# A change to a kernel

A Trainium2 kernel in raw Bass. Each change is traced through the code before it is run; then its result is given, and at the end why.

## The inputs

From the reference program:

~~~python
D_MODEL = 1024
BATCH = 1
SEQ = 512
DEPTH = 1
GRID_W = 64
CTX_LEN = 256
N_MIXERS = 2
N_A_LAYERS = (DEPTH + N_MIXERS - 1) // N_MIXERS
N_B_LAYERS = DEPTH // N_MIXERS
POOL_WINDOWS = (2, 4, 8, 16)
POOL_GROUPS = 4
POOL_GROUP_DIM = D_MODEL // POOL_GROUPS
NA_HEADS = 16
NA_HEAD_DIM = D_MODEL // NA_HEADS
WIN_H = 8
WIN_W = 16
COL_BAND = 2 * WIN_W
D_FF = 2816
CONV_W = 3
ADA_CHUNKS = 6
EPS = 1e-6
NEG_INF = -1e30
DEPTH_2 = 2
N_GDN_LAYERS = (DEPTH_2 + N_MIXERS - 1) // N_MIXERS
N_GLA_LAYERS = DEPTH_2 // N_MIXERS
CHUNK = 64
CONV_K = 4
GDN_HEADS = 8
GDN_DK = 128
GDN_DV = 256
GDN_KEY = GDN_HEADS * GDN_DK
GDN_VAL = GDN_HEADS * GDN_DV
GDN_QKV = 2 * GDN_KEY + GDN_VAL
GDN_IN = GDN_QKV + GDN_VAL + 2 * GDN_HEADS
GLA_HEADS = 4
GLA_DK = 128
GLA_DV = 256
GLA_KEY = GLA_HEADS * GLA_DK
GLA_VAL = GLA_HEADS * GLA_DV
GLA_RANK = 16
GLA_GATE_NORM = 16.0
GLA_IN = 2 * GLA_KEY + 2 * GLA_VAL + GLA_RANK
DEEP_ALPHA = (2.0 * DEPTH_2) ** 0.25
LN_EPS = 1e-5
RMS_EPS = 1e-6
def setup_inputs(seed=0):
    out = dict(first_inputs(seed))
    for name, value in second_inputs(seed + 1).items():
        if name != "x":
            out[name + "_2"] = value
    return out
def setup_inputs(seed=0):
    import zlib
    import numpy as np
    out = dict(_drawn_inputs(seed))
    spreads = {}
    factors = {'mix_pre_g': 3.259,
     'mix_post_g': 3.391,
     'ffn_pre_g': 2.707,
     'ffn_post_g': 3.387,
     'ffn_conv_b': 6.656,
     'gdn_norm_w_2': 8.0,
     'gla_b_gk_2': 6.773,
     'gla_norm_w_2': 8.0}
    for name, (base, spread) in spreads.items():
        noise = np.random.default_rng([zlib.crc32(name.encode()), seed]).standard_normal(out[name].shape)
        drawn = base * np.exp(spread * noise) if base else spread * noise
        out[name] = __import__('jax').numpy.asarray(drawn.astype(out[name].dtype))
    for name, factor in factors.items():
        out[name] = (out[name] * factor).astype(out[name].dtype)
    return out
~~~

## The kernel

This version passes the check below. Parts that the changes do not touch are left out, as marked.

~~~python
import concourse.bass as bass
from concourse import mybir
from concourse.alu_op_type import AluOpType as ALU
from contextlib import ExitStack
P = 128
T, D = 512, 1024
TT, KD = T // P, D // P
DFF = 2816
FC = DFF // P
POOL_GROUPS, POOL_WINDOWS = 4, (2, 4, 8, 16)
GDIM = D // POOL_GROUPS
BAND = P + 16
H, DK, DV = 8, 128, 256
# ... lines 14 to 45 left out
def build(nc, a, out, debug=None):
# ... lines 47 to 81 left out
    pool_scale_row = at("pool_scale_row", PH, [D])
# ... lines 83 to 91 left out
    pool_w = at("pool_w", PH + 32 * KB, [POOL_GROUPS, GDIM // P, GDIM])
# ... lines 93 to 98 left out
    SH1, SC1, SH2, SC2, PRE1, PRE2 = range(6)
# ... lines 100 to 110 left out
    val = at("val", PH, [TT, H, DV])
    qkt = at("qkt", PH + 32 * KB, [2, H, T])
    attn = at("attn", PH + 64 * KB, [TT, H, P])
    neg = at("neg", PH + 80 * KB, [TT, H, P])
    kdec = at("kdec", PH + 80 * KB, [TT, H, P])
    state = at("state", PH + 96 * KB, [H, DV])
# ... lines 117 to 161 left out
    with ExitStack() as ctx:
        ps = ctx.enter_context(nc.psum_tensor("ps", [P, 8, 512], f32))
        made = {}
        def S(name):
            if name not in made:
                made[name] = ctx.enter_context(nc.semaphore(name))
            return made[name]
# ... lines 169 to 179 left out
        def tok(i):
            return slice(i * P, (i + 1) * P)
# ... lines 182 to 207 left out
        def _(sp):
            def unit(u, src):
                slot, view = src
                sp.dma_start(raw[:, slot, :].rearrange("p (k n) -> p k n", k=view.shape[1]), view)\
# ... lines 212 to 223 left out
            w_lout = a["gla_w_out_2"][0].rearrange("(u k p) n -> u p k n", p=P, k=2)
            def ada_unit(u):
                if u >= ADA_SLOTS:
                    sp.wait_ge(S("ada_used"), u - ADA_SLOTS + 1)
                sp.dma_start(ada[:, u % ADA_SLOTS], ada_v[u // 4, u % 4]).then_inc(ada_full[u % ADA_SLOTS], 16)
            sp.dma_start(rows[0:KD, 0, :], a["c"][0].rearrange("(k n) -> k n", n=P)).then_inc(S("rows_in"), 16)
# ... lines 230 to 235 stand in the diff
            sp.dma_start(pool_w[:, 2:4], a["pool_w"][0][2:4].rearrange("g (k p) n -> p g k n", p=P)).then_inc(S("pool_in"), 16)
            for u in range(8, 12):
                ada_unit(u)
            unit(0, (0, w_up[0, 0]))
            for u in range(12, 20):
                ada_unit(u)
            sp.wait_ge(S("g2_zero"), 1)
            sp.dma_start(g2_acc[0:1, :], a["ada_b"][:, 5 * D:6 * D]).then_inc(S("g2_bias"), 16)
            unit(1, (1, w_up[1, 0]))
            for u in range(20, ADA):
                ada_unit(u)
            with sp.Fori(1, UP // 2) as i:
                for s in range(2):
                    sp.wait_ge(unit_split, i * 2 + s - 1)
                    unit(None, (s, one(w_up[s], i)))
            def stream(first, n, view):
                with sp.Fori(0, n // 2) as i:
                    for s in range(2):
                        sp.wait_ge(unit_split, first + i * 2 + s - 1)
                        unit(None, ((first + s) % 2, one(view, i * 2 + s)))
                if n % 2:
                    sp.wait_ge(unit_split, first + n - 2)
                    unit(None, ((first + n - 1) % 2, view[n - 1]))
            stream(U_DOWN, DOWN, w_down)
            def gin_unit(n):
                sp.wait_ge(unit_split, U_GIN + n - 1)
# ... lines 262 to 264 left out
            sp.wait_ge(S("neg_done"), 8)
            for b in range(4):
                sp.dma_start(row_order(diag_in[b]), diag_block(neg, b)).then_inc(S("diag_moved"), 16)
            sp.wait_ge(S("diag_moved"), 64)
            sp.dma_start(diag[:].rearrange("p r c -> p (r c)"), diag_in.rearrange("b q r c -> (b q) (r c)")).then_inc(S("diag_read"), 16)
            for n in range(8, 13):
                gin_unit(n)
            sp.wait_ge(S("diag_done"), 2 * 30 + 1)
            sp.dma_start(diag_out.rearrange("b q r c -> (b q) (r c)"), diag[:].rearrange("p r c -> p (r c)")).then_inc(S("diag_moved"), 16)
            sp.wait_ge(S("diag_moved"), 80)
            sp.wait_ge(S("tinv_zero"), 1)
            for b in range(4):
                sp.dma_start(diag_block(tinv, b), row_order(diag_out[b])).then_inc(S("diag_read"), 16)
            for n in range(13, 20):
                gin_unit(n)
            sp.wait_ge(S("sv_mm"), (TT - 1) * H)
            for tt in range(TT):
                sp.dma_start(xres[:, tt, :], x_spill[tt * P:(tt + 1) * P, :]).then_inc(S("x_in"), 16)
# ... lines 283 to 286 left out
            with sp.Fori(0, (LIN_V + LIN_GATE) // 2) as i:
                for s in range(2):
                    sp.wait_ge(unit_split, U_LIN + LIN_QK + i * 2 + s - 1)
                    unit(None, ((U_LIN + s) % 2, w_wide[ds(i, 1), s].rearrange("a p k n -> p (a k) n")))
            stream(U_LOUT, LOUT, w_lout)
            for tt in range(TT - 1):
                sp.wait_ge(S("ln2_done"), tt + 1)
                sp.dma_start(out[0, tt * P:(tt + 1) * P, :], xres[:, tt, :]).then_inc(S("out_written"), 16)
            for half in range(2):
                c = slice(half * 512, half * 512 + 512)
                sp.wait_ge(S("ln2_done"), TT + half)
                sp.dma_start(out[0, (TT - 1) * P:TT * P, c], xres[:, TT - 1, c]).then_inc(S("out_written"), 16)
            sp.wait_ge(S("out_written"), 16 * (TT + 1))
        @block.gpsimd
        def _(pool):
            nc.gpsimd.memset(ones[:], 1.0).then_inc(S("prepared"), 1)
            nc.gpsimd.memset(group_rows[:], 0.0).then_inc(S("prepared"), 1)
            nc.gpsimd.memset(one_col[:], 0.0).then_inc(S("prepared"), 1)
            nc.gpsimd.memset(gate_bias[:], 0.0).then_inc(S("prepared"), 1)
            pool.wait_ge(S("prepared"), 4)
            for c in range(4):
# ... lines 308 to 313 stand in the diff
                    part = slice(n, n + UNIT // 4)
                    rest = nc.gpsimd.tensor_tensor(lo[:, part], raw[:, s, part], hi[:, part].bitcast(f32), ALU.subtract)
                rest.then_inc(unit_split, 1)
            def low_pair(i, crossed=False):
                for s in range(2):
                    w = 1 - s if crossed else s
                    low(i * 2 + s, s, wh[:, w, :], wl[:, w, :])
            pool.wait_ge(S("mods_done"), 3)
# ... lines 322 to 341 left out
        def _(act):
# ... lines 343 to 394 left out
            cb = a["ffn_conv_b"][0].rearrange("(k n) -> k n", n=P)
# ... lines 396 to 398 left out
            act.dma_start(rows[nch:2 * nch, 2, :], cb).then_inc(S("rows_in"), 16)
# ... lines 400 to 409 left out
            for tt in range(TT):
                act.wait_ge(S("x_in"), 16 * TT)
# ... lines 412 to 416 left out
            for cb in range(KD):
                act.wait_ge(S("pool_mm"), POOL_GROUPS + cb + 1)
                act.wait_ge(S("cols_done"), 4)
                nc.scalar.activation(pooled[:, cb, :], ps[:, 4 + cb % 4, :], ACT.Copy).then_inc(S("pooled_done"), 1)
            act.wait_ge(S("mods_done"), 2)
            act.wait_ge(S("pooled_done"), KD)
            for cb in range(KD):
                nc.scalar.activation(pooled[:, cb, :], pooled[:, cb, :], ACT.Copy, scale=mod_cols[:, SC1, cb:cb + 1])\
                    .then_inc(S("pooled_done"), 1)
            def norm_square(what, tt):
                act.wait_ge(S("y_mm") if what == "y" else S("x1_done"), tt + 1)
# ... lines 428 to 431 left out
            def norm_scale(tt):
                act.wait_ge(S("inverse_done"), 2 + NORM_ORDER.index(("u", tt)))
                act.wait_ge(S("pool_mm"), POOL_GROUPS + KD)
# ... lines 435 to 463 left out
            act.wait_ge(S("mods_done"), 5)
# ... lines 465 to 473 left out
            act.wait_ge(S("y_mm"), TT)
            row(post2_row[:], a["ffn_post_g"][0], "alog_in")
            def conv_middle(i, s, sub):
                chunk = i * 2 + sub + s * FC
# ... lines 478 to 482 left out
                act.wait_ge(S("cols_done"), 3)
                nc.scalar.activation(conv_out[:, s, sub, :], ps[:, 2 * s + sub, :], ACT.Identity,
                                     scale=conv_taps[:, 0, ds(chunk + 2 * FC, 1)],
                                     bias=conv_taps[:, 1, ds(chunk + 2 * FC, 1)]).then_inc(S("conv_mid"), 1)
# ... lines 487 to 531 left out
            def conv_first(n, sub):
                piece = 2 * n + sub
                if sub == 0:
                    act.wait_ge(S("qkv_half"), n + 1)
                else:
                    act.wait_ge(w_used, U_GIN + n + 1)
                if n >= 9:
                    act.wait_ge(S("v_turned"), 2 * (n - 8))
                act.wait_ge(S("conv_silu"), max(piece - 1, 0))
                act.wait_ge(S("cols_done"), 3)
                ch = (8, 0, 16)[min(n // 4, 2)] + 2 * (n % 4 if n < 8 else n - 8) + sub
                nc.scalar.activation(conv_v[:, sub, :], ps[:, piece_bank(piece), :], ACT.Copy,
                                     scale=gdn_taps[:, 3, ch:ch + 1]).then_inc(S("tap3"), 1)
            def silu(n, sub):
                act.wait_ge(S("qkv_conv"), 2 * n + sub + 1)
                dst = qkt[:, 1 - n // 4, 2 * (n % 4) + sub, :] if n < 8 else conv_v[:, sub, :]
                nc.scalar.activation(dst, conv_v[:, sub, :], ACT.Silu).then_inc(S("conv_silu"), 1)
            def square(n):
                act.wait_ge(S("conv_silu"), 2 * n + 2)
                nc.scalar.activation(squares[:, n], qkt[:, 1 - n // 4, 2 * (n % 4):2 * (n % 4) + 2, :], ACT.Square).then_inc(S("sq_done"), 1)
# ... lines 552 to 554 left out
            def decay(i):
                act.wait_ge(S("dec_diff"), 2 * i + 2)
                nc.scalar.activation(attn[:, i], attn[:, i], ACT.Exp).then_inc(S("dec_exp"), 1)
# ... lines 558 to 567 left out
            conv_first(0, 0)
# ... lines 569 to 576 left out
            conv_first(0, 1)
# ... lines 578 to 580 left out
            conv_first(1, 0)
# ... lines 582 to 586 left out
            def second(n):
                conv_first(n, 1)
                high_gin(n + 2)
                silu(n, 1)
            def first(n):
                conv_first(n, 0)
# ... lines 593 to 623 left out
            conv_first(11, 0)
# ... lines 625 to 628 left out
            conv_first(12, 0)
# ... lines 630 to 633 left out
            conv_first(13, 0)
            silu(13, 0)
            for i in (2, 3):
                prod_copy(i, 5)
            second(13)
            conv_first(14, 0)
            for i in (2, 3):
                prod_copy(i, 6)
            silu(14, 0)
# ... lines 643 to 655 stand in the diff
                first_output(h)
            high_gin(17)
            def new_values(n):
                act.wait_ge(S("sv_mm"), n - H + 1)
                nc.scalar.activation(val[:, n // H, n % H, :], ps[:, 2 + n % 2, 0:DV], ACT.Copy, scale=scal[:, VSC, n // H, n % H:n % H + 1])\
                    .then_inc(S("vn_done"), 1)
            def output_copy(n):
                act.wait_ge(S("o_mm"), n + 1)
                if n // H < TT - 1:
                    act.wait_ge(S("kv_mm"), n + 1)
                nc.scalar.activation(val[:, n // H, n % H, :], ps[:, 4 + n % 2, DV:2 * DV], ACT.Copy).then_inc(S("o_copied"), 1)
            def output_square(n):
                act.wait_ge(S("o_joined"), n - H + 1)
                square_sum(junk_o[:], val[:, n // H, n % H, :], coef[:, 0, n // H, n % H:n % H + 1])
# ... lines 670 to 677 left out
            def output_scale(h):
                act.wait_ge(S("coef_done"), 1)
                for tt in range(TT):
                    sc = nc.scalar.activation(val[:, tt, h, :], val[:, tt, h, :], ACT.Copy, scale=coef[:, 3, tt, h:h + 1])
# ... lines 682 to 788 left out
        def _(v):
# ... lines 790 to 811 left out
            V.tensor_copy(bgk_norm[:], ps[:, 6, KD:KD + LH + DV // P]).then_inc(S("cols_done"), 1)
            V.tensor_copy(conv_taps[:].rearrange("p a n -> p (a n)"), ps[:, 7, 16:16 + 8 * FC]).then_inc(S("cols_done"), 1)
            V.tensor_copy(gdn_taps[:].rearrange("p a n -> p (a n)"), ps[:, 7, 16 + 8 * FC:16 + 8 * FC + P]).then_inc(S("cols_done"), 1)
            v.wait_ge(S("rows_turned"), 1)
            V.tensor_copy(cond_cols[:].rearrange("p a k -> p (a k)"), ps[:, 6, 14:62]).then_inc(S("cols_done"), 1)
            v.wait_ge(S("cols_done"), 4)
            v.wait_ge(S("vec_mm"), 1)
            V.tensor_copy(pool_scale_row[:], bank2(2)).then_inc(S("vec_done"), 1)
            v.wait_ge(S("vec_mm"), 2)
            V.tensor_copy(post1_row[:], bank2(0)).then_inc(S("vec_done"), 1)
            def band_sums():
                for g in range(POOL_GROUPS):
                    v.wait_ge(S("pool_mm"), g + 1)
                    V.tensor_copy(band_sum[:, g, :], ps[:, 4 + g, :]).then_inc(S("cols_done"), 1)
            def ada_sum(j):
                v.wait_ge(S("ada_used"), 4 * j + 4)
                if j >= 2:
                    v.wait_ge(S("mod_mm"), j - 1)
                if j == 2:
                    v.wait_ge(S("post_in"), 32)
                    V.tensor_tensor(ada_part[:, j % 2, :], ps[:, j % 2, :], gate_bias[:, 0:512], ALU.add).then_inc(S("ada_summed"), 1)
                else:
                    if j == 4:
                        v.wait_ge(S("ada_summed"), 4)
                    V.tensor_copy(ada_part[:, j % 2, :], ps[:, j % 2, :]).then_inc(S("ada_summed"), 1)
            def mod_col(j, b, which, gain=None):
                v.wait_ge(S("mod_mm"), j + 1)
                out, bias = mod_cols[:, which, :], cond_cols[:, which, :]
                if gain is None:
# ... lines 841 to 847 stand in the diff
            def add_mixed(tt):
                y = bank2(4 + 2 * (tt % 2))
                V.scalar_tensor_tensor(y, y, stat[:, 1, tt:tt + 1], g1_row[:], ALU.mult, ALU.mult).then_inc(S("scaled"), 1)
                own("scaled")
                V.tensor_tensor(xres[:, tt, :], xres[:, tt, :], y, ALU.add).then_inc(S("x1_done"), 1)
            def turned_out(tt):
# ... lines 854 to 858 left out
            ada_sum(0)
            mod_col(0, 2, SH1)
            def scale_weights(part):
                v.wait_ge(S("pool_in"), 32)
                v.wait_ge(S("vec_done"), 2)
                g = slice(2 * part, 2 * part + 2)
                V.tensor_tensor(pool_w[:, g], pool_w[:, g],
                                pool_scale_row[:].rearrange("p (g n) -> p g n", n=GDIM)[:, g].unsqueeze(2)
                                .broadcast_to([P, 2, GDIM // P, GDIM]), ALU.mult).then_inc(S("cols_done"), 1)
            ada_sum(1)
            mod_col(1, 3, SC1, PRE1)
# ... lines 870 to 882 stand in the diff
            add_mixed(0)
            norm("y", 1)
            add_mixed(1)
            norm("u", 0)
            norm("y", 2)
# ... lines 888 to 896 left out
            ada_sum(4)
# ... lines 898 to 901 left out
            v.wait_ge(S("mods_done"), 5)
# ... lines 903 to 913 left out
            def up_taps(i, s, sub):
                chunk = i * 2 + sub + s * FC
                src, dst = ps[:, 2 * s + sub, :], conv_out[:, s, sub, :]
                v.wait_ge(S("conv_mid"), i * 4 + 2 * s + sub + 1)
                V.scalar_tensor_tensor(dst[:, 1:T], src[:, 0:T - 1], conv_taps[:, 0, ds(chunk, 1)], dst[:, 1:T],
                                       ALU.mult, ALU.add).then_inc(S("conv_left"), 1)
                v.wait_ge(S("conv_left"), i * 4 + 2 * s + sub + 1)
                V.scalar_tensor_tensor(dst[:, 0:T - 1], src[:, 1:T], conv_taps[:, 1, ds(chunk, 1)], dst[:, 0:T - 1],
# ... lines 922 to 964 left out
            V.tensor_tensor(g2_row[:], bank2(6), post2_row[:], ALU.mult).then_inc(S("mods_done"), 1)
            with v.Fori(4, UP // 2 - 1) as i:
                taps_and_product(i)
            v.wait_ge(S("mods_done"), 6)
# ... lines 969 to 993 left out
            def taps(n, sub):
                piece = 2 * n + sub
                src, dst = ps[:, piece_bank(piece), :], conv_v[:, sub, :]
                ch = (8, 0, 16)[min(n // 4, 2)] + 2 * (n % 4 if n < 8 else n - 8) + sub
                v.wait_ge(S("tap3"), piece + 1)
                for j in (1, 2, 3):
                    if j > 1:
                        v.wait_ge(S("tap_mid"), piece * 2 + j - 1)
                    V.scalar_tensor_tensor(dst[:, j:T], src[:, 0:T - j], gdn_taps[:, 3 - j, ch:ch + 1], dst[:, j:T], ALU.mult, ALU.add)\
                        .then_inc(S("qkv_conv") if j == 3 else S("tap_mid"), 1)
# ... lines 1004 to 1051 left out
            def attention(c):
# ... lines 1053 to 1057 left out
                at_.then_inc(S("attn_done"), 1)
            def values(h, half):
# ... lines 1060 to 1062 left out
                V.tensor_tensor(val[:, 2 * half:2 * half + 2, h, :], ps[:, 3, :].rearrange("p (t n) -> p t n", n=DV),
                                scal[:, RKI, 2 * half:2 * half + 2, h:h + 1].broadcast_to([P, 2, DV]), ALU.mult).then_inc(S("val_done"), 1)
# ... lines 1065 to 1083 left out
            def keys_decayed(i):
                v.wait_ge(S("ktok_mm"), i + 1)
                V.tensor_tensor(kdec[:, i], bank2(4 + 2 * (i % 2)).rearrange("p (h n) -> p h n", n=P),
                                scal[:, KDS, i, :].unsqueeze(2).broadcast_to([P, H, P]), ALU.mult).then_inc(S("kdec_done"), 1)
            def solved_first(h, n):
                v.wait_ge(S("u_mm"), h + n)
                b, c = first_home(h)
                V.tensor_tensor(val[:, 0, h:h + n, :], ps[:, b, c.start:c.start + n * DV].rearrange("p (h n) -> p h n", n=DV),
                                scal[:, VSC, 0, h:h + n].unsqueeze(2).broadcast_to([P, n, DV]), ALU.mult).then_inc(S("u_done"), 1)
# ... lines 1093 to 1105 left out
            V.scalar_tensor_tensor(scal[:, GLOG], ba_tmp[:, 3], -1.0, alog_dt[:, 0, :].unsqueeze(1).broadcast_to([P, TT, H]),
                                   ALU.mult, ALU.mult).then_inc(S("glog_done"), 1)
            taps(0, 1)
# ... lines 1109 to 1111 left out
            taps(1, 0)
# ... lines 1113 to 1115 left out
            taps(1, 1)
            dec(2)
            dec(3)
            taps(2, 0)
            dec(4)
            dec(5)
            taps(2, 1)
# ... lines 1123 to 1128 left out
            taps(3, 0)
            negated(0)
            negated(1)
            taps(3, 1)
            negated(2)
            negated(3)
            taps(4, 0)
# ... lines 1136 to 1138 left out
            taps(4, 1)
            negated(5)
            negated(6)
            taps(5, 0)
            negated(7)
            taps(5, 1)
# ... lines 1145 to 1147 left out
            taps(6, 0)
            substitute(26, 22)
            taps(6, 1)
            substitute(21, 18)
            taps(7, 0)
            substitute(17, 14)
            taps(7, 1)
            attention(0)
            substitute(13, 12)
            taps(8, 0)
            substitute(11, 10)
            taps(8, 1)
# ... lines 1160 to 1163 left out
            taps(9, 0)
            substitute(9, 8)
            taps(9, 1)
# ... lines 1167 to 1172 left out
            taps(10, 0)
# ... lines 1174 to 1180 left out
            taps(10, 1)
# ... lines 1182 to 1188 left out
            taps(11, 0)
            taps(11, 1)
# ... lines 1191 to 1196 left out
            taps(12, 0)
            level_6(0)
            level_6(1)
            taps(12, 1)
# ... lines 1201 to 1206 left out
            taps(13, 0)
            taps(13, 1)
# ... lines 1209 to 1214 left out
            taps(14, 0)
            level_6(2)
            level_6(3)
            taps(14, 1)
            keys_decayed(2)
            solved_first(0, 2)
            values(6, 0)
            values(6, 1)
            solved_first(2, 2)
# ... lines 1224 to 1230 stand in the diff
                kv = ps[:, 6 + n % 2, 0:DV]
                if i == 0:
                    V.tensor_copy(state[:, h, :], kv).then_inc(S("s_done"), 1)
                else:
                    V.scalar_tensor_tensor(state[:, h, :], state[:, h, :], scal[:, GL, i, h:h + 1], kv, ALU.mult, ALU.add)\
                        .then_inc(S("s_done"), 1)
            def join_outputs(i, h):
                n = i * H + h
                v.wait_ge(S("o_copied"), n + 1)
                V.scalar_tensor_tensor(val[:, i, h, :], ps[:, 4 + n % 2, 0:DV], scal[:, KEG, i, h:h + 1], val[:, i, h, :], ALU.mult, ALU.add)\
                    .then_inc(S("o_joined"), 1)
            def rest_of(i, h):
                m = (i - 1) * H + h
# ... lines 1244 to 1251 stand in the diff
            new_state(0, 4)
            new_state(0, 5)
            solved_first(7, 1)
            for h in range(6, H):
                new_state(0, h)
            for n in range(H, TT * H + 2):
                if n < TT * H:
                    rest_of(n // H, n % H)
                if n - 2 >= H:
                    i, h = (n - 2) // H, (n - 2) % H
                    if i < TT - 1:
                        new_state(i, h)
# ... lines 1264 to 1279 left out
            def layer_norm(stage, name, summed, banks, split=None, halved=None):
# ... lines 1281 to 1310 left out
                v.wait_ge(S("x_in"), 32 * TT)
# ... lines 1312 to 1333 left out
            V.tensor_tensor(eg2[:].rearrange("p h (t c) -> p (h t) c", c=P), b_chunk[:, :, P - 1:P].broadcast_to([P, LH * TT, P]),
# ... lines 1335 to 1339 left out
            def merge(item):
                mask = (ident[:] if item == 0 else masks[:, item - 1, :]).bitcast(u32).unsqueeze(1).broadcast_to([P, TT, P])
# ... lines 1342 to 1349 left out
            for l in range(LEVELS):
# ... lines 1351 to 1354 left out
                mid = b4[:, :, 0, n - 1:n].broadcast_to([P, LH * T // (2 * n), n])
# ... lines 1356 to 1365 left out
            def gate_weight(j):
                v.wait_ge(S("lv_done"), TT * (LIN_V // 2 + j // 2 + 1))
                V.tensor_tensor(gg[:, :, j, :], gg[:, :, j, :], norm_w2[:].unsqueeze(1).broadcast_to([P, TT, DV]), ALU.mult)\
                    .then_inc(S("lgate_done"), 1)
            def gate_weight_pair(tt):
                v.wait_ge(S("lv_done"), TT * ((LIN_V + LIN_GATE) // 2 - 1) + tt + 1)
                V.tensor_tensor(gg[:, tt, LIN_GATE // 2:LIN_GATE, :], gg[:, tt, LIN_GATE // 2:LIN_GATE, :],
                                norm_w2[:].unsqueeze(1).broadcast_to([P, LIN_GATE // 2, DV]), ALU.mult).then_inc(S("lgate_done"), 1)
# ... lines 1374 to 1409 left out
        def _(pe):
            X = nc.tensor
            def turn(o, x, n=P):
                return X.transpose(o, x, ident[0:n, 0:n])
            def keep_busy(n, b):
                for _ in range(n):
                    X.matmul(ps[:, b, 0:256], ones[:, 0:1].broadcast_to([P, P]), group_rows[:, 0:1].broadcast_to([P, 256]),
# ... lines 1417 to 1425 left out
            def ada_unit(j, n):
                u = 4 * j + n
                pe.wait_ge(ada_full[u % ADA_SLOTS], 16 * (u // ADA_SLOTS + 1))
                if n == 0 and j >= 2:
                    pe.wait_ge(S("ada_summed"), j - 1)
                for b in range(2):
                    k = 2 * n + b
                    for half in range(2):
                        c = 32 * (2 * b + half)
                        mm = X.matmul(ps[c:c + 32, j % 2, :], c_col[:, k:k + 1].broadcast_to([P, 32]),
                                      ada[:, u % ADA_SLOTS, b, half * 512:half * 512 + 512], start=(n == 0), stop=(n == 3))
                mm.then_inc(S("ada_used"), 1)
            def mod_col(j, b, half):
                pe.wait_ge(S("ada_summed"), j + 1)
                for k in range(4):
                    n = 4 * half + k
                    for c in range(0, P, 32):
                        mm = X.matmul(ps[c:c + 32, b, n:n + 1], ada_part[:, j % 2, k * P + c:k * P + c + 32], group_rows[:, half:half + 1],
# ... lines 1444 to 1446 left out
            def mod_row(j, b):
                pe.wait_ge(S("ada_summed"), j + 1)
                for half in range(2):
                    mm = X.matmul(ps[:, b + half, :], group_rows[:, half:half + 1].broadcast_to([P, P]), ada_part[:, j % 2, :], start=True, stop=True)
                mm.then_inc(S("mod_mm"), 1)
            def pool_block(cb):
                if cb >= 4:
                    pe.wait_ge(S("pooled_done"), cb - 3)
                for tt in range(TT):
                    if cb == 0:
                        pe.wait_ge(S("xn_done"), tt + 1)
                    c0, nc_ = band_start(tt), band_cols(tt)
# ... lines 1459 to 1475 stand in the diff
                mm.then_inc(S("turned"), 1)
            def turn_normed(tt):
                pe.wait_ge(S("xn_done"), TT + tt + 1)
                if tt < 2:
                    pe.wait_ge(S("x1_done"), 3 + tt)
# ... lines 1481 to 1484 left out
            for r, b in ((0, 2), (32, 0)):
                for half in range(2):
                    mm = X.matmul(ps[:, b + half, :], ones[r:r + 1, 0:1].broadcast_to([1, P]), vec_rows[r:r + 1, half * 512:half * 512 + 512],
# ... lines 1488 to 1490 left out
            pe.wait_ge(S("cols_done"), 4)
            keep_busy(2, 4)
            pe.wait_ge(S("band_in"), 16)
            for g in range(POOL_GROUPS):
                for tt in range(TT):
                    c0, nc_ = band_start(tt), band_cols(tt)
                    mm = X.matmul(ps[:, 4 + g, c0:c0 + nc_], ones[:, 0:1].broadcast_to([P, P]), pool_band[:, g, tt, 0:nc_],
                                  start=(tt == 0), stop=(tt == TT - 1), skip_group_check=True)
                mm.then_inc(S("pool_mm"), 1)
            pe.wait_ge(S("vec_done"), 2)
            ada_unit(0, 0)
            ada_unit(0, 1)
            pe.wait_ge(S("cols_done"), 8)
            for cb in range(4):
                pool_block(cb)
            ada_unit(0, 2)
            ada_unit(0, 3)
            for cb in range(4, KD):
                pool_block(cb)
            mod_col(0, 2, 0)
            mod_col(0, 2, 1)
            for n in range(4):
                ada_unit(1, n)
            mod_col(1, 3, 0)
# ... lines 1515 to 1528 stand in the diff
            ada_unit(3, 1)
            ada_unit(3, 2)
            ada_unit(3, 3)
            turn_normed(0)
            pe.wait_ge(S("mods_done"), 3)
            mod_col(3, 2, 0)
            ada_unit(4, 0)
            ada_unit(4, 1)
            turn_normed(1)
            mod_col(3, 2, 1)
            ada_unit(4, 2)
            ada_unit(4, 3)
# ... lines 1541 to 1563 left out
            pe.wait_ge(S("mods_done"), 5)
# ... lines 1565 to 1569 left out
            for half in range(2):
                mm = X.matmul(ps[:, 6 + half, :], ones[:, 0:1].broadcast_to([P, P]), g2_acc[:, half * 512:half * 512 + 512], start=True, stop=True)
# ... lines 1572 to 1574 left out
            def down_unit(u0, n, lh, ll, ready, turn_done, banks_read=None, between=None):
# ... lines 1576 to 1582 left out
                for u in range(n - 2):
# ... lines 1584 to 1596 left out
                    elif u == 0 and between:
                        for tt in (0, 2, 1, 3):
                            if tt in between:
                                between[tt]()
# ... lines 1601 to 1671 left out
            def chunk(n, sub, *between, end=()):
                piece = 2 * n + sub
                if sub == 0:
                    pe.wait_ge(unit_split, U_GIN + n + 1)
                reused = piece - 3 if piece < 2 * GIN_QK else piece - 2
                if reused > 0:
                    pe.wait_ge(S("qkv_conv"), reused)
                mm = col_chunk(w_slot(U_GIN + n), sub, ps[:, piece_bank(piece), :],
                               lambda k: [step() for at_k, step in between if at_k == k])
                mm.then_inc(S("qkv_half") if sub == 0 else w_used, 1)
                for step in end:
                    step()
            def sums(n):
# ... lines 1685 to 1692 left out
                for u in range(first, last + 1):
                    j = (u - first) // 2
                    for sub in range(2):
                        c = 2 * (u % 2) + sub
                        mm = X.matmul(ps[32 * c:32 * c + 32, 6, :], one_col[:, 32 - j:64 - j], squares[:, u, sub, :],
                                      start=(j == 0), stop=(u + 2 > last))
                mm.then_inc(S("ss_mm"), 1)
            def turn_sums(n):
                pe.wait_ge(S("sums_copied"), n + 1)
                for tt in range(TT):
                    mm = turn(ps[:, 6, tok(tt)], sum_rows[:, tok(tt)])
                mm.then_inc(S("ss_mm"), 1)
            def gc_row(c):
# ... lines 1706 to 1710 left out
                for h in range(4 * g, 4 * g + 4):
                    mm = X.matmul(ps[:, cell_bank(c), (h % 4) * P:(h % 4 + 1) * P], scal[:, GLOG, i, h:h + 1].broadcast_to([P, P]), tri[:],
                                  start=True, stop=True)
                mm.then_inc(S("gcrow_mm"), 1)
            def keys_keys(c):
# ... lines 1716 to 1721 left out
                for h in range(4 * g, 4 * g + 4):
                    mm = X.matmul(ps[:, cell_bank(8 + c), (h % 4) * P:(h % 4 + 1) * P], qkt[:, 1, h, tok(i)], qkt[:, 1, h, tok(i)],
                                  start=True, stop=True)
                mm.then_inc(S("kk_mm"), 1)
            def keys_queries(c):
# ... lines 1727 to 1729 left out
                else:
                    pe.wait_ge(S("attn_done"), c - 2)
                pe.wait_ge(S("conv_silu"), 4 * g + 12)
                for h in range(4 * g, 4 * g + 4):
                    mm = X.matmul(ps[:, cell_bank(16 + c), (h % 4) * P:(h % 4 + 1) * P], qkt[:, 1, h, tok(i)], qkt[:, 0, h, tok(i)],
                                  start=True, stop=True)
                mm.then_inc(S("kq_mm"), 1)
            def turn_values(h, half):
# ... lines 1738 to 1740 left out
                for tt in (2 * half, 2 * half + 1):
                    for sub in range(2):
                        o = (tt % 2) * DV + sub * P
                        mm = turn(ps[:, 3, o:o + P], conv_v[:, sub, tok(tt)])
# ... lines 1745 to 1747 left out
            def level_first(i, level):
                if level == 5:
                    if i == 0:
                        pe.wait_ge(S("attn_done"), 8)
                    elif i == 1:
                        pe.wait_ge(S("mean_done"), 1 + 2 * TT + TT + 3)
                        pe.wait_ge(S("gc_exp"), 3)
                    else:
                        pe.wait_ge(S("kdec_done"), i - 1)
                n = 4 * (i // 2) + i % 2 + (3 if level == 6 else 1)
                pe.wait_ge(S("yt_done"), n)
                for h in range(H):
                    o = head2(4 + 2 * (i % 2), h)
                    if level == 6:
                        mm = X.matmul(o[64:128, 0:64], neg[0:64, i, h, 64:128], turned_inv[0:64, i % 2, h, 0:64], start=True, stop=True)
                    else:
                        for r in (slice(0, 64), slice(64, 128)):
                            k = slice(r.start, r.start + 32)
                            mm = X.matmul(o[r, 0:32], neg[k, i, h, r], turned_inv[k, i % 2, h, 0:32], start=True, stop=True)
                mm.then_inc(S("p1_mm"), 1)
            def level_second(i, level):
                n = 4 * (i // 2) + i % 2 + (3 if level == 6 else 1)
                pe.wait_ge(S("prod_done"), n)
                for h in range(H):
                    o = head2(4 + 2 * (i % 2), h)
                    if level == 6:
                        mm = X.matmul(o[0:64, 64:128], prods[i % 2][64:128, h, 0:64], tinv[64:128, i, h, 64:128], start=True, stop=True)
                    else:
                        for r in (slice(0, 64), slice(64, 128)):
                            m, n = slice(r.start, r.start + 32), slice(r.start + 32, r.stop)
                            mm = X.matmul(o[m, n], prods[i % 2][r, h, 0:32], tinv[r, i, h, n], start=True, stop=True)
                mm.then_inc(S("yy_mm"), 1)
            def turn_keys_of(i):
                pe.wait_ge(S("y_done"), 4 * (i // 2) + i % 2 + 3)
                for h in range(H):
                    mm = turn(head2(4 + 2 * (i % 2), h), qkt[:, 1, h, tok(i)])
                mm.then_inc(S("ktok_mm"), 1)
            def solve_first(h):
                b, c = first_home(h)
                pe.wait_ge(S("val_done"), 2 * h + 1 if h < H - 1 else 2 * H)
                pe.wait_ge(S("y_done"), 8)
                if 4 <= h < H - 1:
                    pe.wait_ge(S("kdec_done"), 3)
                X.matmul(ps[:, b, c], tinv[:, 0, h, :], val[:, 0, h, :], start=True, stop=True).then_inc(S("u_mm"), 1)
            def do(f, *args):
# ... lines 1793 to 1798 stand in the diff
                pe.wait_ge(S("glog_done"), 1)
                pe.wait_ge(S("masks_in"), 64)
                pe.wait_ge(S("prepared"), 1)
                X.matmul(ps[:, 7, 64:96], tri[:], glog, start=True, stop=True)
                X.matmul(ps[:, 7, 96:128], ones[:, 0:1].broadcast_to([P, P]), glog, start=True, stop=True).then_inc(S("gc_mm"), 1)
            chunk(1, 0, (3, gate_sums))
            chunk(1, 1, (3, do(gc_row, 0)), (6, do(gc_row, 1)))
            chunk(2, 0, (3, do(gc_row, 2)), (6, do(gc_row, 3)))
            chunk(2, 1, (3, do(gc_row, 4)), (4, do(sums, 0)), (6, do(gc_row, 5)), end=[do(turn_sums, 0)])
            chunk(3, 0, (3, do(gc_row, 6)), (6, do(gc_row, 7)))
            chunk(3, 1, (3, do(keys_keys, 0)), (6, do(keys_keys, 1)))
            chunk(4, 0, (3, do(keys_keys, 2)), (6, do(keys_keys, 3)))
            chunk(4, 1, (2, do(sums, 1)), (4, do(keys_keys, 4)), (6, do(turn_sums, 1)))
            chunk(5, 0, (3, do(keys_keys, 5)), (6, do(keys_keys, 6)))
            chunk(5, 1, (3, do(keys_keys, 7)))
            chunk(6, 0)
            chunk(6, 1)
            chunk(7, 0)
            chunk(7, 1)
            chunk(8, 0, (3, do(keys_queries, 0)), (6, do(keys_queries, 1)))
            chunk(8, 1, (3, do(keys_queries, 2)), end=[do(sums, 2)])
            chunk(9, 0, end=[do(turn_values, 0, 0)])
            chunk(9, 1, (3, do(turn_values, 0, 1)), (6, do(turn_sums, 2)), end=[do(keys_queries, 3)])
            chunk(10, 0, (3, do(keys_queries, 4)), (6, do(turn_values, 1, 0)), end=[do(turn_values, 1, 1)])
            chunk(10, 1, (3, do(keys_queries, 5)), (6, do(keys_queries, 6)), end=[do(keys_queries, 7)])
            chunk(11, 0, (6, do(turn_values, 2, 0)), end=[do(turn_values, 2, 1)])
            chunk(11, 1, (4, both(level_first, 0, 5)), end=[both(level_second, 0, 5)])
            chunk(12, 0, (6, do(turn_values, 3, 0)), end=[do(turn_values, 3, 1), both(level_first, 0, 6)])
            chunk(12, 1, (4, both(level_second, 0, 6)), end=[both(turn_keys_of, 0)])
            chunk(13, 0, (7, do(turn_values, 4, 0)), end=[do(turn_values, 4, 1)])
            chunk(13, 1, (4, both(level_first, 2, 5)), end=[both(level_second, 2, 5)])
# ... lines 1830 to 1836 stand in the diff
                    pe.wait_ge(S("qkv_conv"), 2 * (GIN_QK + GIN_V))
                else:
                    pe.wait_ge(S("r_done"), m - 1)
                pe.wait_ge(S("s_done"), m + 1)
                X.matmul(ps[:, m % 2, 0:DV], qkt[:, 1, h, tok(i)], state[:, h, :], start=True, stop=True).then_inc(S("ks_mm"), 1)
            def solve_state(n):
                i, h, m = n // H, n % H, n - H
                pe.wait_ge(S("r_done"), m + 1)
                if m < 2:
                    pe.wait_ge(S("u_done"), 5)
# ... lines 1847 to 1876 stand in the diff
            outputs(0, 4)
            outputs(0, 5)
            solve_first(7)
            for h in range(6, H):
                outputs(0, h)
            for n in range(H, TT * H + 2):
# ... lines 1883 to 1886 left out
                if n - 2 >= H:
                    outputs((n - 2) // H, (n - 2) % H)
            def token_unit(slot, j, midway=None):
                whk = wh[:, slot, :].rearrange("p (k n) -> p k n", n=2 * UC)
                wlk = wl[:, slot, :].rearrange("p (k n) -> p k n", n=2 * UC)
                for tt in range(TT):
# ... lines 1893 to 1896 left out
                    elif j % 2 == 0:
# ... lines 1898 to 1904 left out
                    elif j % 2:
                        mm.then_inc(S("lv_mm"), 1)
            def turn_outputs(h):
# ... lines 1908 to 1910 left out
                for k in range(2):
                    for tt in range(TT):
                        mm = turn(ps[:, 4 + 2 * (h % 2) + k, tok(tt)], val[:, tt, h, k * P:(k + 1) * P])
                mm.then_inc(S("og_turned"), 1)
            pe.wait_ge(S("r_done"), (TT - 1) * H)
            pe.wait_ge(S("vn_done"), (TT - 1) * H)
            for h in range(H):
                u = U_GIN + GIN_QK + GIN_V + h
                pe.wait_ge(unit_split, u + 1)
                for sub in range(2):
# ... lines 1921 to 1923 left out
                    between = (lambda k: turn_outputs(h) if k == KD // 2 else None) if sub == 1 else None
                    col_chunk(w_slot(u), sub, ps[:, p % 4, :], between).then_inc(w_used if sub else S("gate_half"), 1)
# ... lines 1926 to 1928 left out
            down_unit(U_GOUT, GOUT, lambda k, tt: ogt_h[:, k, tok(tt)], lambda k, tt: ogt_l[:, k, tok(tt)],
# ... lines 1930 to 1940 left out
            for h in range(LH):
                X.matmul(ps[:, 4 + h, :], gk_up[:, h * DK:(h + 1) * DK], gk_low[:], start=True, stop=True).then_inc(S("gk_mm"), 1)
# ... lines 1943 to 1956 left out
            for j in range(LIN_V + LIN_GATE):
# ... lines 1958 to 1968 left out
                for h in range(LH):
                    for tt in range(TT):
                        early, late = slice(tt * P, tt * P + 64), slice(tt * P + 64, (tt + 1) * P)
                        if j < LEVELS - 1:
                            for s in range(0, P, 32):
                                b32 = slice(tt * P + s, tt * P + s + 32)
                                mm = X.matmul(ps[s:s + 32, 4 + h, b32], (kg if j == 0 else zg)[:, h, b32], (qg if j == 0 else zg)[:, h, b32],
                                              start=True, stop=True)
                        elif j == LEVELS - 1:
                            for a in (tt * P, tt * P + 64):
                                s = a % P
                                mm = X.matmul(ps[s:s + 32, 4 + h, a + 32:a + 64], zg[:, h, a:a + 32], zg[:, h, a + 32:a + 64], start=True, stop=True)
                        else:
                            mm = X.matmul(ps[0:64, 4 + h, late], zg[:, h, early], zg[:, h, late], start=True, stop=True)
                mm.then_inc(S("lev_mm"), 1)
            for tt in range(TT - 1):
# ... lines 1985 to 1988 left out
                for h in range(LH):
                    n = tt * LH + h
                    X.matmul(ps[:, n // 2, (n % 2) * DV:(n % 2 + 1) * DV], kd_tok[:, h, tt, :], vg[:, tt, h, :], start=True, stop=True)\
# ... lines 1992 to 2058 left out
        for tt in range(TT):
# ... lines 2060 to 2078 left out
~~~

## The check

Each version is built for the chip and then run in the instruction-level simulator with its race detector on. The run must end, and the outputs must be finite and agree with the reference within bounds. A version can fail by a data race, a semaphore race, a deadlock, NaN or inf, wrong values, a read of memory that it has not written, or a refusal by the build. The simulator fills memory that was never written with NaN and refuses most reads of bytes that still belong to an earlier tile. The race detector takes semaphore waits and drains, with what follows from them, as order. Queue order serves between TensorE's matmuls and transposes, except in the row-tile case below; on another engine it does not order a compute instruction's write after an earlier compute instruction's read, whatever the distance. It also counts as data races, when nothing orders them, two engines on one PSUM bank and 32-partition quadrant, reads included; two matmuls from different row tiles of one tiling mode into one bank and quadrant; and two Pool instructions in which different Q7 cores both read or both write the same 16 partitions, the cores being counted from each operand's start partition. A wait on an engine's compute instruction covers its earlier compute instructions. Most reads of SBUF or PSUM bytes last written under another tensor's name are refused, padding included.

## Change 1, to the kernel above

~~~diff
--- before.py
+++ after.py
@@ -230,6 +230,7 @@
             sp.dma_start(ident[:], a["consts"][:, 0:P]).then_inc(S("ident_in"), 16)
             for tt in range(TT):
                 sp.dma_start(xres[:, tt, :], a["x"][0, tt * P:(tt + 1) * P, :]).then_inc(S("x_in"), 16)
+            sp.wait_ge(S("x_in"), 16 * TT)
             for u in range(8):
                 ada_unit(u)
             sp.dma_start(pool_w[:, 0:2], a["pool_w"][0][0:2].rearrange("g (k p) n -> p g k n", p=P)).then_inc(S("pool_in"), 16)
@@ -308,6 +309,10 @@
                 nc.gpsimd.memset(group_rows[32 * c:32 * c + 1, c % 2:c % 2 + 1], 1.0).then_inc(S("prepared"), 1)
             pool.wait_ge(S("prepared"), 8)
             nc.gpsimd.memset(one_col[:, 32:33], 1.0).then_inc(S("prepared"), 1)
+            pool.wait_ge(S("pool_in"), 32)
+            pool.wait_ge(S("vec_done"), 1)
+            nc.gpsimd.tensor_tensor(pool_w[:, 2:4], pool_w[:, 2:4], pool_scale_row[:].rearrange("p (g n) -> p g n", n=GDIM)[:, 2:4].unsqueeze(2)
+                                    .broadcast_to([P, 2, GDIM // P, GDIM]), ALU.mult).then_inc(S("pool_scaled"), 1)
             def low(u, s, hi, lo):
                 pool.wait_ge(hi_done, u + 1)
                 for n in range(0, UNIT, UNIT // 4):
@@ -643,13 +648,13 @@
             second(14)
             conv_first(15, 0)
             silu(15, 0)
-            conv_first(15, 1)
             def first_output(h):
                 act.wait_ge(S("o_mm"), h + 1)
                 square_sum(junk_o[:], ps[:, 4 + h % 2, 0:DV], coef[:, 0, 0, h:h + 1])
                 act.wait_ge(S("kv_mm"), h + 1)
                 nc.scalar.activation(val[:, 0, h, :], ps[:, 4 + h % 2, 0:DV], ACT.Copy).then_inc(S("o_copied"), 1)
             first_output(0)
+            conv_first(15, 1)
             first_output(1)
             silu(15, 1)
             for h in range(2, H):
@@ -841,7 +846,7 @@
                     V.tensor_tensor(out, ps[:, b, 0:KD], bias, ALU.add).then_inc(S("mods_done"), 1)
                 else:
                     V.scalar_tensor_tensor(out, ps[:, b, 0:KD], 1.0, bias, ALU.add, ALU.add).then_inc(S("cols_done"), 1)
-                    v.wait_ge(S("cols_done"), 9 if which == SC1 else 12)
+                    v.wait_ge(S("cols_done"), 9 if which == SC1 else 11)
                     V.tensor_tensor(out, out, cond_cols[:, gain, :], ALU.mult).then_inc(S("mods_done"), 1)
             def norm(what, tt):
                 inv_root(stat[:, 1 if what == "y" else 2, tt:tt + 1], D, EPS, TT + NORM_ORDER.index((what, tt)) + 1)
@@ -870,13 +875,13 @@
             v.wait_ge(S("mods_done"), 2)
             v.wait_ge(S("cols_done"), 8)
             for cb in range(KD):
-                if cb % 4 == 0:
-                    scale_weights(cb // 4)
+                if cb == 0:
+                    scale_weights(0)
                 v.wait_ge(S("pooled_done"), KD + cb + 1)
                 V.scalar_tensor_tensor(pooled[:, cb, :], band_sum[:, cb // 2, :], mod_cols[:, SH1, cb:cb + 1], pooled[:, cb, :],
                                        ALU.mult, ALU.add).then_inc(S("pooled_ready"), 1)
+            ada_sum(2)
             norm("y", 0)
-            ada_sum(2)
             v.wait_ge(S("mod_mm"), 3)
             V.tensor_tensor(g1_row[:], bank2(2), post1_row[:], ALU.mult).then_inc(S("mods_done"), 1)
             v.wait_ge(S("mods_done"), 3)
@@ -1224,7 +1229,6 @@
             taps(15, 0)
             solved_first(4, 2)
             solved_first(6, 1)
-            taps(15, 1)
             def new_state(i, h):
                 n = i * H + h
                 v.wait_ge(S("kv_mm"), n + 1)
@@ -1244,8 +1248,10 @@
                 v.wait_ge(S("ks_mm"), m + 1)
                 V.scalar_tensor_tensor(val[:, i, h, :], ps[:, m % 2, 0:DV], scal[:, KEG, i, h:h + 1], val[:, i, h, :],
                                        ALU.mult, ALU.subtract, reverse1=True).then_inc(S("r_done"), 1)
-            for h in range(3):
-                new_state(0, h)
+            new_state(0, 0)
+            taps(15, 1)
+            new_state(0, 1)
+            new_state(0, 2)
             values(7, 0)
             new_state(0, 3)
             values(7, 1)
@@ -1459,17 +1465,23 @@
                     mm = X.matmul(ps[:, 4 + cb % 4, c0:c0 + nc_], xn[:, tt, cb * P:(cb + 1) * P],
                                   pool_band[:, cb // 2, tt, 0:nc_], start=(tt == 0), stop=(tt == TT - 1), skip_group_check=True)
                 mm.then_inc(S("pool_mm"), 1)
-            def mixed(tt):
+            def mixed(tt, between=None):
                 if tt >= 2:
                     pe.wait_ge(S("x1_done"), tt - 1)
                 for g in range(POOL_GROUPS):
                     if tt == 0:
-                        pe.wait_ge(S("cols_done"), 10 + g // 2)
+                        if g < 2:
+                            pe.wait_ge(S("cols_done"), 10)
+                        else:
+                            pe.wait_ge(S("pool_scaled"), 1)
                         pe.wait_ge(S("pooled_ready"), 2 * g + 2)
                     for k in range(2):
                         mm = X.matmul(ps[:, 4 + 2 * (tt % 2) + g // 2, (g % 2) * GDIM:(g % 2 + 1) * GDIM],
                                       pooled[:, 2 * g + k, tt * P:(tt + 1) * P], pool_w[:, g, k, :], start=(k == 0), stop=(k == 1))
-                mm.then_inc(S("y_mm"), 1)
+                    if g == POOL_GROUPS - 1:
+                        mm.then_inc(S("y_mm"), 1)
+                    if between:
+                        between(g)
             def turn_tile(x, b):
                 for k in range(KD):
                     mm = turn(ps[:, b + k // 4, (k % 4) * P:(k % 4 + 1) * P], x[:, k * P:(k + 1) * P])
@@ -1515,14 +1527,12 @@
             mod_col(1, 3, 1)
             keep_busy(4, 0)
             pe.wait_ge(S("pooled_done"), KD)
-            mixed(0)
-            ada_unit(2, 0)
-            ada_unit(2, 1)
-            ada_unit(2, 2)
-            ada_unit(2, 3)
-            pe.wait_ge(S("mods_done"), 2)
-            mod_row(2, 2)
-            mixed(1)
+            mixed(0, lambda g: ada_unit(2, g))
+            def gate_row(g):
+                if g == 0:
+                    pe.wait_ge(S("mods_done"), 2)
+                    mod_row(2, 2)
+            mixed(1, gate_row)
             mixed(2)
             ada_unit(3, 0)
             mixed(3)
@@ -1793,6 +1803,28 @@
                 return lambda: f(*args)
             def both(f, i, *level):
                 return lambda: (f(i, *level), f(i + 1, *level))
+            def outputs(i, h):
+                n = i * H + h
+                if n < 2:
+                    pe.wait_ge(S("u_done"), 3 + n)
+                elif n - 2 < H:
+                    pe.wait_ge(S("o_copied"), n - 1)
+                else:
+                    pe.wait_ge(S("o_joined"), n - 1 - H)
+                o = ps[:, 4 + n % 2, :]
+                if i == 0:
+                    pe.wait_ge(S("u_done"), min(h // 2 + 1, 4) + h // (H - 1))
+                    pe.wait_ge(S("attn_done"), 8)
+                    X.matmul(o[:, 0:DV], attn[:, i, h, :], val[:, i, h, :], start=True, stop=True).then_inc(S("o_mm"), 1)
+                else:
+                    pe.wait_ge(S("vn_done"), n - H + 1)
+                    X.matmul(o[:, 0:DV], qkt[:, 0, h, tok(i)], state[:, h, :], start=True, stop=True)
+                    X.matmul(o[:, DV:2 * DV], attn[:, i, h, :], val[:, i, h, :], start=True, stop=True).then_inc(S("o_mm"), 1)
+                if i < TT - 1:
+                    if n >= 2:
+                        pe.wait_ge(S("s_done"), n - 1)
+                    pe.wait_ge(S("kdec_done"), i + 1)
+                    X.matmul(ps[:, 6 + n % 2, 0:DV], kdec[:, i, h, :], val[:, i, h, :], start=True, stop=True).then_inc(S("kv_mm"), 1)
             first_unit(U_GIN, 0, turn_x2, beta_gate, turn_gates)
             glog = scal[:, GLOG].rearrange("p t h -> p (t h)")
             def gate_sums():
@@ -1830,7 +1862,7 @@
             chunk(14, 0, (6, do(turn_values, 5, 0)), end=[do(turn_values, 5, 1), both(level_first, 2, 6)])
             chunk(14, 1, (4, both(level_second, 2, 6)), end=[do(turn_keys_of, 2)])
             chunk(15, 0, (4, both(solve_first, 0)), (6, do(turn_values, 6, 0)), end=[do(turn_values, 6, 1), both(solve_first, 2)])
-            chunk(15, 1, (3, both(solve_first, 4)), (6, do(solve_first, 6)))
+            chunk(15, 1, (2, both(solve_first, 4)), (4, do(solve_first, 6)), (7, do(outputs, 0, 0)))
             def read_state(n):
                 i, h, m = n // H, n % H, n - H
                 if m < 2:
@@ -1847,30 +1879,8 @@
                 else:
                     pe.wait_ge(S("vn_done"), m - 1)
                 X.matmul(ps[:, 2 + m % 2, 0:DV], tinv[:, i, h, :], val[:, i, h, :], start=True, stop=True).then_inc(S("sv_mm"), 1)
-            def outputs(i, h):
-                n = i * H + h
-                if n < 2:
-                    pe.wait_ge(S("u_done"), 3 + n)
-                elif n - 2 < H:
-                    pe.wait_ge(S("o_copied"), n - 1)
-                else:
-                    pe.wait_ge(S("o_joined"), n - 1 - H)
-                o = ps[:, 4 + n % 2, :]
-                if i == 0:
-                    pe.wait_ge(S("u_done"), min(h // 2 + 1, 4) + h // (H - 1))
-                    pe.wait_ge(S("attn_done"), 8)
-                    X.matmul(o[:, 0:DV], attn[:, i, h, :], val[:, i, h, :], start=True, stop=True).then_inc(S("o_mm"), 1)
-                else:
-                    pe.wait_ge(S("vn_done"), n - H + 1)
-                    X.matmul(o[:, 0:DV], qkt[:, 0, h, tok(i)], state[:, h, :], start=True, stop=True)
-                    X.matmul(o[:, DV:2 * DV], attn[:, i, h, :], val[:, i, h, :], start=True, stop=True).then_inc(S("o_mm"), 1)
-                if i < TT - 1:
-                    if n >= 2:
-                        pe.wait_ge(S("s_done"), n - 1)
-                    pe.wait_ge(S("kdec_done"), i + 1)
-                    X.matmul(ps[:, 6 + n % 2, 0:DV], kdec[:, i, h, :], val[:, i, h, :], start=True, stop=True).then_inc(S("kv_mm"), 1)
-            for h in range(3):
-                outputs(0, h)
+            outputs(0, 1)
+            outputs(0, 2)
             turn_values(7, 0)
             outputs(0, 3)
             turn_values(7, 1)
~~~

### Trace

1. Hunks in order.
 - SP gains `sp.wait_ge(S("x_in"), 16 * TT)` before the first eight ada units.
 - Pool scales `pool_w[:, 2:4]` by `pool_scale_row`, with new semaphore `pool_scaled`.
 - ACT issues `conv_first(15, 1)` after `first_output(0)`.
 - DVE's SC2 constant for `cols_done` goes from 12 to 11.
 - DVE drops `scale_weights(1)` and puts `ada_sum(2)` before `norm("y", 0)`.
 - DVE puts `taps(15, 1)` after `new_state(0, 0)`.
 - PE's `mixed` gains `between`; `ada_unit(2, *)` runs inside `mixed(0)` (banks 4, 5, with ada in bank 0), and `mod_row(2, 2)` (banks 2, 3) inside `mixed(1)` (banks 6, 7).
 - PE's `outputs` is defined earlier, and `outputs(0, 0)` runs at k=7 of `chunk(15, 1)`, writing banks 4 and 6.

2. SP wait. Four DMAs add 16 each, so 64 is reached exactly when all have landed. The next `x_in` increments come much later, after `sv_mm`. Nothing feeding these loads waits on another engine in the printed lines. No cycle arises.

3. Pool's multiply: are its operands written? `pool_w` comes from two DMAs of 16 each, and `pool.wait_ge(S("pool_in"), 32)` takes the full sum. `pool_scale_row` is the first `vec_done` increment on DVE, so 1 covers it. DVE's remaining `scale_weights(0)` touches groups 0:2 and Pool touches 2:4, so the bytes are disjoint. Both only read `pool_scale_row`.
 Legality: all operands are in SBUF and none in PSUM. The shape is [P, 2, 2, 256] on each side, the same operand form that DVE took. The declared dtype is left out, but Pool already runs `tensor_tensor` in `low`.
 Q7 cores: the `group_rows` memsets start at partition 32c, so core 0 serves them, but `pool.wait_ge(S("prepared"), 8)` follows them. The later `one_col` memset and the multiply both start at partition 0, so each core keeps its own partitions.

4. Does Pool's new blocking close a cycle? Pool needs SP's second `pool_in` DMA, which stands after ada units 0 to 7. If any of those wait for a slot, `ada_used` comes from PE's `ada_unit(0, *)` and `ada_unit(1, *)`, all before `mixed(0)`. SP's `g2_zero` wait stands after the `pool_in` DMA. Pool's earlier memsets are already issued. PE's only new need is `pe.wait_ge(S("pool_scaled"), 1)` in `mixed(0)`. No cycle.

5. Later tensors such as `val` and `qkt` reuse the PH bytes. Is Pool's access ordered before them? Pool's completion goes to `pool_scaled`, which PE waits for before g=2; the last matmul raises `y_mm`, ACT's `norm_square` waits for it, and DVE follows through the norm. The chain carries Pool's read and write along.

6. `cols_done` by hand: bgk, conv taps, gdn taps and cond give 4; `band_sums` gives 8; SC1 gives 9; `scale_weights(0)` gives 10; SC2 gives 11. The changed constant 11 matches, and `mixed(0)`'s wait of 10 for g < 2 covers the first half. For g=2 and 3 the weights come from Pool, and the wait was changed with them. Other waits printed use 8 or less. The count agrees.

7. `mixed(0, lambda g: ada_unit(2, g))`. Sequence: g=0 to bank 4, `ada_unit(2, 0)` to bank 0, g=1 to bank 4, ada to bank 0, g=2 to bank 5, ada, g=3 with `y_mm`, ada.
 Does interleaving break an accumulation? The zero region is one bank by quadrant, per the Trainium skill's PSUM page, and the banks differ. Each g's k=0,1 pair is closed before the ada matmuls.
 Bank 0's earlier reader is `ada_sum(0)`; `ada_unit(2, 0)` waits `ada_summed` ≥ 1. `y_mm` is put on g=3's last matmul before `between(3)`, so it still covers all of mixed(0).
 Supply: units 8 to 11 are issued by SP after `pool_in`, with slot waits on `ada_used` from units that PE has already run. It advances.

8. DVE's swap. `ada_sum(2)` waits `ada_used` 12, `mod_mm` 1 and `post_in` 32. PE reaches 12 after `mixed(0)`, which needs `pooled_ready` 8, incremented before `ada_sum(2)` in DVE order. `norm("y", 0)` needs `y_mm` 1, raised earlier still. Then `mod_row(2, 2)` in `mixed(1)` after g=0 waits `mods_done` 2 and `ada_summed` 3, both available.
 Could `post_in` be issued by something waiting on `norm("y", 0)`? Its issuing line is left out. Before the change `ada_summed` 3 already had to precede `y_mm` 2, so only a dependence on that first norm would matter, and no printed line shows one.
 Banks: `mod_row` writes 2 and 3, whose readers (SH1 and SC1) are covered by `mods_done` 2. `mixed(1)` g=0 writes bank 6 before that wait; ACT's last copies of banks 6 and 7 are covered by `pe.wait_ge(S("pooled_done"), KD)`. `g1_row` reads 2, 3 while PE writes 6, 7.

9. `outputs(0, 0)` in `chunk(15, 1)`. Waits: `u_done` 3, then 1, `attn_done` 8 and `kdec_done` 1. `u_done` 3 is `solved_first(4, 2)`, which needs `u_mm` 6, from `both(solve_first, 4)` at k=2. DVE reaches it after `taps(15, 0)`, needing `tap3` 31 from `conv_first(15, 0)`, which needs `qkv_half` 16 and `v_turned` 14, both given by the end of `chunk(15, 0)`. `solve_first(6)` needs `val_done` 13, that is `values(6, 0)`, before that DVE point. So PE at k=7 unblocks.
 Banks: 4 and 6 were guarded by the same `u_done` 3 before. The open chunk bank differs: `read_state` for banks 0, 1 waits on `qkv_conv`, which indicates the value pieces live there. `first_home` and `piece_bank` are left out.

10. ACT and DVE around it. ACT: `silu(15, 0)`, `first_output(0)` (o_mm 1, kv_mm 1), `conv_first(15, 1)` (`w_used` for chunk 15), `first_output(1)` (o_mm 2), `silu(15, 1)` (`qkv_conv` 32).
 DVE: `new_state(0, 0)` (kv_mm 1), `taps(15, 1)` (tap3 32), `new_state(0, 1)`, `new_state(0, 2)`.
 PE: finishes the chunk, `outputs(0, 1)` (u_done 4, from `solved_first(6, 1)`), `outputs(0, 2)` (o_copied 1, s_done 1), then `turn_values(7, 0)` after the silu. Every wait is satisfied by an earlier instruction; `outputs(0, 3)` needs `o_copied` 2 from `first_output(1)`. No ring of waits.
 `conv_v[:, 1]`: `conv_first(15, 1)` keeps its own waits `conv_silu` 30 and `v_turned` 14.

11. Early writes: `first_output(0)` overwrites `val[:, 0, 0, :]` only after `kv_mm` 1, which covers both PE reads. `state[:, 0]` and `junk_o` are now written before the chunk's end. Whether either shares bytes with something the last chunk matmuls read is set in left-out address lines; the activations and weight slots those matmuls read serve the gate units afterwards as well, so a clash there is unlikely.

12. Definitions: `outputs` uses only `S`, `ps`, `tok` and buffers, all defined above. `gate_row` returns None and `mm` in `mixed` is not clobbered.

13. Weighing: no fault was found. The riskiest new access is PE's read of Pool-scaled `pool_w[:, 2:4]`, closed by `pe.wait_ge(S("pool_scaled"), 1)`; next is `outputs(0, 0)` inside the chunk, closed by `pe.wait_ge(S("u_done"), 3 + n)`. The residual risk is hidden aliasing under `state` and `junk_o`. The forecast is a pass.

Verdict before the run: it passes the check (chance of passing: 81 in 100).

### Result

The version passed the check. It also gave the right result on a Trainium2 chip.

## Why change 1 passed

A near version failed with a semaphore race:

~~~text
SemaphoreRace: SP (I-156) waits for semaphore $113 x_in >= 48, which can be met by SP (I-151) (incremented it to 16), SP (I-152) (incremented it to 32), SP (I-153) (incremented it to 48) and also by SP (I-152) (incremented it to 32), SP (I-153) (incremented it to 48), SP (I-154) (incremented it to 64): on hardware the wait may pass after either.
~~~

From that version to this one:

~~~diff
--- before.py
+++ after.py
@@ -231,5 +231,5 @@
             for tt in range(TT):
                 sp.dma_start(xres[:, tt, :], a["x"][0, tt * P:(tt + 1) * P, :]).then_inc(S("x_in"), 16)
-            sp.wait_ge(S("x_in"), 16 * 3)
+            sp.wait_ge(S("x_in"), 16 * TT)
             for u in range(8):
                 ada_unit(u)
~~~

Four `x_in` loads of `xres` are in flight together, each adding 16, and the new SP wait follows them. It could most easily have broken in its threshold. `sp.wait_ge(S("x_in"), 16 * TT)` asks for 64, the sum of all four, so only one set of increments can meet it.

The near version asked for `16 * 3`. Its message says that 48 "can be met by" I-151, I-152 and I-153, and also by I-152, I-153 and I-154: three loads out of four, without saying which. That rule comes from the message. The Trainium skill's DMA page supplies the chip's side: the SDMA engines finish independently, and completions of different DMAs on one semaphore can fill a smaller count early.

Other new accesses are closed in the code. Pool's multiply of `pool_w[:, 2:4]` follows `pool.wait_ge(S("pool_in"), 32)` and `pool.wait_ge(S("vec_done"), 1)`; PE reads the result after `pe.wait_ge(S("pool_scaled"), 1)`. The early `outputs(0, 0)` follows `pe.wait_ge(S("u_done"), 3 + n)`.

The trace in hindsight. The forecast was right. Step 2 closed the decisive place: 64 is the full sum, though the step did not try a partial threshold.

Step 6 is false in "Other waits printed use 8 or less": `9 if which == SC1` is also a printed wait, met by SC1's own increment to 9. Its count to 11 stands.

Step 5 (the norm's chain), step 8 (where `post_in` is issued), step 9 (the open chunk's bank, inferred from `read_state`) and step 11 (aliasing under `state` and `junk_o`) rested on left-out lines or a guess. The pass settles these doubts for the simulator's check; the chip run showed a right result, but does not show each ordering separately.

To carry over. When a wait is added after several DMAs that share one semaphore, check that its threshold is the full sum of the increments in flight; a smaller multiple does not say which transfers have landed, unless each increment it leaves out is ordered after the wait or after the increments it counts.
